# A change to a kernel

A Trainium2 kernel in raw Bass. Each change is traced through the code before it is run; then its result is given, and at the end why.

## The inputs

From the reference program:

~~~python
D_MODEL = 1024
BATCH = 1
SEQ = 512
DEPTH = 2
MLA_HEADS = 8
MLA_NOPE = 64
MLA_ROPE = 32
MLA_V = 64
MLA_Q_RANK = 768
MLA_KV_RANK = 256
DSA_HEADS = 4
DSA_DIM = 64
IDX_HEADS = 8
IDX_DIM = 32
DSA_TOPK_MAX = 256
RET_HEADS = 4
RET_DK = 64
RET_DV = 64
RET_CHUNK = 128
D_FF = 4 * D_MODEL
ROPE_THETA = 10000.0
EPS = 1e-6
Q_BLOCK = 128
MIX_WIDTH = MLA_HEADS * MLA_V + DSA_HEADS * DSA_DIM + RET_HEADS * RET_DV
MLA_COLS = (MLA_Q_RANK, MLA_KV_RANK, MLA_ROPE)
DSA_COLS = (DSA_HEADS * DSA_DIM, DSA_DIM, DSA_DIM, IDX_HEADS * IDX_DIM, IDX_DIM, IDX_HEADS)
RET_COLS = (RET_HEADS * RET_DK, RET_HEADS * RET_DK, RET_HEADS * RET_DV, RET_HEADS * RET_DV)
SPLITS = MLA_COLS + DSA_COLS + RET_COLS
IN_WIDTH = sum(SPLITS)
HEAD_DIM = 64
N_GDN = 6
N_NSA = 6
N_NSA_KV = 2
NSA_REP = N_NSA // N_NSA_KV
N_SB = 4
D_GDN = N_GDN * HEAD_DIM
D_NSA = N_NSA * HEAD_DIM
D_NSA_KV = N_NSA_KV * HEAD_DIM
D_SB = N_SB * HEAD_DIM
D_MIX = D_GDN + D_NSA + D_SB
GDN_CONV = 4
GDN_CHUNK = 64
def setup_inputs(seed=0):
    out = dict(first_inputs(seed))
    for name, value in second_inputs(seed + 1).items():
        if name != "x":
            out[name + "_2"] = value
    return out
def setup_inputs(seed=0):
    import zlib
    import numpy as np
    out = dict(_drawn_inputs(seed))
    spreads = {}
    factors = {'g_q': 6.91,
     'ln_mix_2': 4.99,
     'gdn_norm_2': 25.567,
     'nsa_pe_k_2': 8.0,
     'nsa_norm_2': 64.0,
     'sb_norm_2': 64.0,
     'ln_ffn_2': 7.472,
     'ln_ple_2': 64.0,
     'ple_norm_2': 185.747,
     'ln_final_2': 169.628,
     'nsa_pe_v_2': 8.0}
    for name, (base, spread) in spreads.items():
        noise = np.random.default_rng([zlib.crc32(name.encode()), seed]).standard_normal(out[name].shape)
        drawn = base * np.exp(spread * noise) if base else spread * noise
        out[name] = jnp.asarray(drawn.astype(out[name].dtype))
    for name, factor in factors.items():
        out[name] = (out[name] * factor).astype(out[name].dtype)
    return out
~~~

## The kernel

This version passes the check below. Parts that the changes do not touch are left out, as marked.

~~~python
import math
from contextlib import ExitStack, contextmanager
import numpy as np
import concourse.bass as bass
from concourse import mybir
from concourse.alu_op_type import AluOpType as ALU
F32 = mybir.dt.float32
F32R = mybir.dt.float32r
I32 = mybir.dt.int32
ACT = mybir.ActivationFunctionType
AX = mybir.AxisListType
P = 128
SEQ = 512
TT = SEQ // P
# ... lines 15 to 42 left out
HD = 64
GDN_H, NSA_H, NSA_G, SB_H = 6, 6, 2, 4
# ... lines 45 to 48 left out
N_CMP = (SEQ - CMP_LEN) // CMP_STRIDE + 1
# ... lines 50 to 72 left out
    tiles = rows // P
# ... lines 74 to 99 left out
        self.engine, self.sem, self.count = engine, sem, 0
# ... lines 101 to 108 left out
        self.ps = ctx.enter_context(nc.psum_tensor("ps", [P, 8, BANK], F32))
# ... lines 110 to 118 left out
    def tile(self, name, shape, dt=F32, **where):
        return self.nc.sbuf_tensor(name + self.tag, shape, dt, **where)
# ... lines 121 to 147 left out
        at = {}
# ... lines 149 to 171 left out
class SplitWeights:
    def __init__(self, core, ctx, name, n_chunks, hi_made, lo_made, gain=None, buf=None):
# ... lines 174 to 176 left out
        self.tiles = [0]
# ... lines 178 to 186 left out
    def make_hi(self, act, j):
# ... lines 188 to 192 left out
        src, g, row = self.c.chunk(self.first + j), self.gain.get(j), self.plan[j][0]
        for k in range(self.plan[j][1]):
            if g is None:
                self.c.nc.scalar.copy(self.part(j, 0, k), src[:, k, :]).then_inc(self.hi_made, 1)
# ... lines 197 to 202 left out
        src, g, row = self.c.chunk(self.first + j), self.gain.get(j), self.plan[j][0]
# ... lines 204 to 220 left out
    nc.tensor.matmul(bank, sh, mh, start=start, stop=False)
    nc.tensor.matmul(bank, sh, ml, start=False, stop=False)
    return nc.tensor.matmul(bank, sl, mh, start=False, stop=stop)
def norm_transpose(c, name, src, groups, gain, half, hl, load=None):
    nc = c.nc
    G = len(groups)
# ... lines 227 to 282 left out
def gemm_tokens(c, name, aT, k_tiles, n_chunks, out, add=None, k0=0):
    nc = c.nc
    deep = [q[1][1] for q in c.queue[c.used:]]
    cols, at = [], 0
# ... lines 287 to 295 left out
    with ExitStack() as ctx, c.stage(name, "hi", "lo", "filled", "act_kept", "dve_kept") as (
# ... lines 297 to 324 left out
        def keep(engine, n, scalar):
            _, _, n0, width = w.plan[cols[n][0]]
            for t in range(TT):
# ... lines 328 to 334 left out
                if scalar:
                    nc.scalar.copy(out(t, n0, width), bank).then_inc(act_kept, 1)
# ... lines 337 to 370 left out
def transpose_tiles(c, name, jobs, also_pool=None, also_act=None, first_dve=None, wait_source=None, by_dve=None,
# ... lines 372 to 378 left out
    def halves(i, dst):
# ... lines 380 to 383 left out
    with c.stage(name, "turned", "act_kept", "dve_kept", "made", "acted", goes_on=goes_on) as (
# ... lines 385 to 389 left out
        def kept(engine, i):
            if i in by_dve:
                engine.wait_ge(dve_kept, by_dve.index(i) + 1)
            else:
                engine.wait_ge(act_kept, by_act.index(i) + 1)
# ... lines 395 to 433 left out
        def _(dve):
            if first_dve is not None:
                first_dve(dve, made)
            for i, (src, m, dst, scale) in enumerate(jobs):
                if i in split:
                    dve.wait_ge(act_kept, by_act.index(i) + 1)
# ... lines 440 to 449 left out
def transpose_split(c, name, src, hl, n):
    nc = c.nc
    with c.stage(name, "turned", "his") as (block, turned, his):
# ... lines 453 to 459 left out
        def _(act):
            for k in range(n):
                act.wait_ge(turned, k + 1)
                nc.scalar.copy(hl[:, 0, k, :], c.banks(k)).then_inc(his, 1)
# ... lines 464 to 468 left out
def relu_squared_gemm(c, name, hl, F, u):
    nc = c.nc
    per_chunk, deep = 4, DM // P // 4
    with ExitStack() as ctx:
        r = ctx.enter_context(c.tile(name + "r", [P, 4, SEQ], F32))
        y = ctx.enter_context(c.tile(name + "y", [P, 4, SEQ], F32))
        with c.stage(name, "hi", "lo", "filled", "relu_done", "squared", "his", "los") as (
# ... lines 476 to 501 left out
            def _(act):
                made = 0
                for g in range(F // per_chunk):
# ... lines 505 to 507 left out
                    for b in range(per_chunk):
# ... lines 509 to 516 left out
                        if f:
                            act.wait_ge(squared, f)
                            nc.scalar.copy(u[:, 0, f - 1, :], y[:, (f - 1) % 4, :]).then_inc(his, 1)
                act.wait_ge(squared, F)
                nc.scalar.copy(u[:, 0, F - 1, :], y[:, (F - 1) % 4, :]).then_inc(his, 1)
# ... lines 522 to 543 left out
class TokenSplit:
    def __init__(self, c, hl, src, turned, his, los):
        self.c, self.hl, self.src = c, hl, src
# ... lines 547 to 554 left out
        bank = self.c.banks(2 * t + b).rearrange("p (k n) -> p k n", n=P)
        part = lambda half: self.hl[:, half, 4 * b:4 * b + 4, t * P:(t + 1) * P]
        return bank, part(0), part(1)
    def high(self, act, t):
        for b in range(2):
            bank, hi, _ = self.views(t, b)
            act.wait_ge(self.turned, 2 * t + b + 1)
            self.c.nc.scalar.copy(hi, bank).then_inc(self.his, 1)
# ... lines 563 to 577 left out
        self.ssq, self.rstd, self.junk, self.xn, self.half = scaled or (None,) * 5
    def piece(self, pe, n, j, t):
        w, c = self.w, self.c
        row, kt, _, width = w.plan[j]
# ... lines 582 to 722 left out
        for i, (half, t) in enumerate(pairs_of_tiles(0, 1)):
# ... lines 724 to 733 left out
    def __init__(self, c, ssq, rstd, half, junk, sems, order=(0, 1, 2, 3)):
        self.c, self.ssq, self.rstd, self.half, self.junk, self.order = c, ssq, rstd, half, junk, order
# ... lines 736 to 757 left out
class Projection:
    def __init__(self, c, w, cols, aT, out, sems, free, ready, rstd=None, bank=None, act_tiles=(0, 2)):
        self.c, self.w, self.cols, self.aT, self.out, self.rstd = c, w, cols, aT, out, rstd
        self.bank = bank or (lambda n, t: (n % 2) * TT + t)
# ... lines 762 to 767 left out
        row, kt, _, width = w.plan[j]
# ... lines 769 to 784 left out
    def wait_kept(self, pe, n, t):
        if t in self.act_tiles:
            pe.wait_ge(self.act_kept, len(self.act_tiles) * n + self.act_tiles.index(t) + 1)
        else:
            pe.wait_ge(self.dve_kept, len(self.dve_tiles) * n + self.dve_tiles.index(t) + 1)
# ... lines 790 to 833 left out
class IndexSearch:
# ... lines 835 to 840 left out
    def tile(self, t):
        return self.score[:, SCORE_AT[t]:SCORE_AT[t] + (t + 1) * P]
# ... lines 843 to 845 left out
        both = self.rows[:, :, 0:I_WI].rearrange("p t (h d) -> p t h d", d=IDX_D)
# ... lines 847 to 860 left out
    def keep_queries(self, act, banks):
        act.wait_ge(self.turned, 1)
        self.c.nc.scalar.copy(self.qiT[:, 0, :], self.c.banks(banks[0]))
        self.c.nc.scalar.copy(self.qiT[:, 1, :], self.c.banks(banks[1])).then_inc(self.act_kept, 1)
# ... lines 865 to 1200 left out
class DeltaGates:
    def __init__(self, c, zab, rows, half, qkv, g, a, e, ea, norm, sq, sems):
        self.c, self.zab, self.rows, self.half, self.qkv, self.g = c, zab, rows, half, qkv, g
# ... lines 1204 to 1206 left out
        W = GDN_H * HD
# ... lines 1208 to 1269 left out
    def total(self, dve, t):
        dve.wait_ge(self.squared, t + 1)
        self.c.nc.vector.tensor_reduce(self.norm[:, t, :], self.sq[:, t % 2, :].rearrange("p (h d) -> p h d", d=HD),
                                       AX.X, ALU.add).then_inc(self.summed, 1)
# ... lines 1274 to 1280 left out
    def scale(self, dve):
        nc, H = self.c.nc, GDN_H
# ... lines 1283 to 1288 left out
        nc.vector.tensor_tensor(self.q4, self.q4, wide(self.norm[:, :, 0:H]), ALU.mult).then_inc(self.normed, 1)
        nc.vector.tensor_tensor(self.k4, self.k4, wide(self.norm[:, :, H:]), ALU.mult).then_inc(self.normed, 1)
        nc.vector.tensor_tensor(self.v4, self.v4, wide(self.g["beta"]), ALU.mult).then_inc(self.normed, 1)
def projections_b(c, hl, cols, rows, half, proj, zab, qkv, g, sT, scratch, cos, sin, pos_i, small_loads, end):
# ... lines 1293 to 1302 left out
    with ExitStack() as ctx:
# ... lines 1304 to 1309 left out
        with c.stage("bin", "hi", "lo", "final_meaned", "final_rooted", "final_rows",
# ... lines 1311 to 1401 left out
            def keep_turned_act(act, f):
                act.wait_ge(c_turned, f + 1)
                nc.scalar.copy(*turned_view(f)).then_inc(c_act, 1)
# ... lines 1405 to 1697 left out
class ReluSquared:
# ... lines 1699 to 1723 left out
    def high(self, act, f):
        act.wait_ge(self.squared, self.base + f + 1)
        self.c.nc.scalar.copy(self.u[:, 0, f, :], self.y[:, f % 4, :]).then_inc(self.his, 1)
# ... lines 1727 to 1842 left out
class ConvGate:
# ... lines 1844 to 1880 left out
        cw, a, bank = self.weight(f), self.acc[:, (self.all + f) % 4, :], self.c.banks(f % 8)
# ... lines 1882 to 1902 left out
    def high(self, act, m):
        act.wait_ge(self.timed, self.base + m + 1)
        self.c.nc.scalar.copy(self.u[:, 0, m, :], self.silus[:, m, :]).then_inc(self.his, 1)
# ... lines 1906 to 1935 left out
class LayerTail:
# ... lines 1937 to 1940 left out
        self.ssq, self.rstd, self.junk, self.half, self.row, self.row_dram = ssq, rstd, junk, half, row, row_dram
# ... lines 1942 to 1951 left out
    def high_p(self, act):
        for k in range(2):
            act.wait_ge(self.p_turned, k + 1)
            self.c.nc.scalar.copy(self.pT[:, 0, k, :], self.c.banks(k)).then_inc(self.p_his, 1)
# ... lines 1956 to 1977 left out
        row, kt = w.plan[j][0:2]
# ... lines 1979 to 2090 left out
def out_and_conv_feed_forward(c, mix, hl, cols, rows, half, p_dram, u, acc, silus, ple, pT, ple_row,
# ... lines 2092 to 2095 left out
    with ExitStack() as ctx:
# ... lines 2097 to 2104 left out
        with c.stage("bff", "hi", "lo", "mix_turned", "mix_his", "mix_los", "out_filled", "out_added", "squares",
# ... lines 2106 to 2198 left out
            def _(dve):
# ... lines 2200 to 2207 left out
                for n, parts in enumerate(down[1].parts):
# ... lines 2209 to 2217 left out
def rope(eng, step, x, cos, sin, tmp, heads, half):
    shape = [P, TT, heads, half]
    x1, x2 = x[:, :, :, 0:half], x[:, :, :, half:2 * half]
    cb = cos.unsqueeze(2).broadcast_to(shape)
    sb = sin.unsqueeze(2).broadcast_to(shape)
# ... lines 2223 to 2252 left out
        self.outs_kept, self.q_his, self.q_los, self.sums, self.gated = sems
# ... lines 2254 to 2267 left out
def softmax_attention(c, name, heads, meanwhile=None, beside=None, ready=None, guest=None,
# ... lines 2269 to 2272 left out
    with ExitStack() as ctx:
# ... lines 2274 to 2281 left out
        with c.stage(name, "scores", "maxed", "probs", "turned", "probsT", "outs", "kept", "step", "pool_step",
# ... lines 2283 to 2289 left out
            def _(pe):
                for i in range(U + 4):
                    if i < U:
# ... lines 2293 to 2303 left out
                        for n, (q, k) in enumerate(pairs):
# ... lines 2305 to 2311 left out
                    if 0 <= u < U:
# ... lines 2313 to 2315 left out
                        elif guest is not None:
                            guest.wait_turn(pe)
                        elif front is not None:
                            front.wait_turn(pe, u)
                        for j in range(units[u][1] + 1):
                            ins = nc.tensor.transpose(c.ps[:, 4 + u % 2, j * P:(j + 1) * P],
                                                      p[:, u % 3, j * P:(j + 1) * P], c.ident)
                        ins.then_inc(turned, 1)
                    u = i - 4
                    if 0 <= u < U:
# ... lines 2326 to 2329 left out
                        elif u % TT == 0 and front is not None:
# ... lines 2331 to 2340 left out
            def _(dve):
                step = Steps(dve, step_sem)
                for i in range(U + 5):
                    if i < U:
# ... lines 2345 to 2350 left out
                        nc.vector.tensor_reduce(negmax[:, i % 8:i % 8 + 1], c.ps[:, i % NS, 0:nk],
                                                AX.X, ALU.max, negate=True).then_inc(maxed, 1)
# ... lines 2353 to 2357 left out
                    if 0 <= u < U and u % TT == TT - 1:
                        h = units[u][0]
                        head, w = heads[h], weight[:, h % 2, :]
                        wide = w.unsqueeze(2).broadcast_to([P, TT, HD])
# ... lines 2362 to 2371 left out
            def _(act):
                for i in range(U + 3):
# ... lines 2374 to 2387 left out
                    if 0 <= u < U:
# ... lines 2389 to 2392 left out
                        nc.scalar.copy(pT[:, u % 2, 0:nk], c.ps[:, 4 + u % 2, 0:nk]).then_inc(probsT, 1)
def retention(c, name, qT, kT, v, decay, out, gate, g_ret, var, beside, queries,
# ... lines 2395 to 2397 left out
    with c.stage(name, "dots", "inners", "outs", "kept", "step", "squares", "q_his", "q_los", "sums", "gated",
# ... lines 2399 to 2401 left out
        def _(pe):
            def dot_pairs(k):
# ... lines 2404 to 2409 left out
                for b in range(2):
                    r = slice(HD * b, HD * (b + 1))
# ... lines 2412 to 2414 left out
            def out_of(h):
# ... lines 2416 to 2418 left out
                elif h == 0:
# ... lines 2420 to 2435 left out
        def _(dve):
# ... lines 2437 to 2448 left out
            for h in range(RET_H):
                dve.wait_ge(squares, h + 1)
                nc.vector.tensor_reduce(var[:, :, h], sq[:, h], AX.X, ALU.add).then_inc(sums, 1)
# ... lines 2452 to 2459 left out
        def _(act):
# ... lines 2461 to 2466 left out
            for h in range(RET_H):
# ... lines 2468 to 2470 left out
                nc.scalar.copy(out[:, :, h, :], o).then_inc(kept, 1)
    return kept, q_his, q_los, sums, gated
def group_norm(nc, pool, step, out, gate, sums, half):
    shape = [P, TT, RET_H, HD]
    wide = lambda r: r.unsqueeze(3).broadcast_to(shape)
    step(nc.gpsimd.tensor_scalar(sums, sums, 1.0 / HD, EPS, ALU.mult, ALU.add))
    step(nc.gpsimd.tensor_tensor(sums, sums, half[:, 0:1].unsqueeze(2).broadcast_to([P, TT, RET_H]), ALU.pow))
    step(nc.gpsimd.tensor_tensor(out, out, wide(sums), ALU.mult))
    step(nc.gpsimd.tensor_tensor(out, out, gate, ALU.mult))
def head_norm(c, name, src, heads, gain, dst, half, center=False, gate=None, scratch=None):
    nc = c.nc
    shape = [P, TT, heads, HD]
    with ExitStack() as ctx:
# ... lines 2484 to 2486 left out
        with c.stage(name, "summed", "power", "rstd", "step") as (
                block, summed, power, rstd, step_sem):
            @block.gpsimd
            def _(pool):
# ... lines 2491 to 2493 left out
                nc.gpsimd.tensor_tensor(
                    ssq, ssq, half[:, 0:1].unsqueeze(2).broadcast_to([P, TT, heads]),
                    ALU.pow).then_inc(rstd, 1)
            @block.vector
            def _(dve):
                step = Steps(dve, step_sem)
                z = src
                if center:
                    step(nc.vector.tensor_reduce(mean[:], src, AX.X, ALU.add))
                    step(nc.vector.tensor_scalar(mean[:], mean[:], -1.0 / HD, None, ALU.mult))
                    step(nc.vector.tensor_tensor(y, src, mean[:].unsqueeze(3).broadcast_to(shape), ALU.add))
                    z = y
                step(nc.vector.tensor_tensor(sq, z, z, ALU.mult))
                nc.vector.tensor_reduce(ssq, sq, AX.X, ALU.add).then_inc(summed, 1)
# ... lines 2508 to 2514 left out
                nc.vector.tensor_tensor(dst, sq, ssq.unsqueeze(3).broadcast_to(shape), ALU.mult)
class RotationTables:
# ... lines 2517 to 2522 left out
    def vector(self, dve):
# ... lines 2524 to 2536 left out
        step(nc.vector.tensor_tensor(ang[:], pos[:].unsqueeze(2).broadcast_to(shape),
                                     self.inv.unsqueeze(1).broadcast_to(shape), ALU.mult))
# ... lines 2539 to 2553 left out
def conv_gemm(c, name, hl, widths, taps, weight, acc, silu_out, times=None):
# ... lines 2555 to 2558 left out
    blocks = sum(sizes)
    F, u = times or (blocks, None)
    with ExitStack() as ctx, c.stage(name, "hi", "lo", "filled", "convolved", "silus", "step", "timed",
# ... lines 2562 to 2568 left out
        def _(pe):
            for g, size in enumerate(sizes):
                if starts[g] + size > 8:
                    pe.wait_ge(convolved, starts[g] + size - 8)
                for j in range(g * deep, (g + 1) * deep):
                    row, kt = w.plan[j][0:2]
                    for b in range(size):
                        for k in range(kt):
                            if b == 0:
                                w.wait_tile(pe, j, k)
                            s = slice(b * P, (b + 1) * P)
# ... lines 2580 to 2585 left out
                        elif row + kt == 8:
                            ins.then_inc(filled, 1)
        @block.vector
        def _(dve):
# ... lines 2590 to 2595 left out
            for g, size in enumerate(sizes):
# ... lines 2597 to 2619 left out
            for m in range(max(0, blocks - F - 2), blocks - F):
                low(m)
        @block.scalar
        def _(act):
            def high(m):
                if m >= 0:
                    act.wait_ge(timed, m + 1)
                    nc.scalar.copy(u[:, 0, m, :], silu_out(m)).then_inc(his, 1)
            made = 0
            for g, size in enumerate(sizes):
# ... lines 2630 to 2638 left out
            if F < blocks:
                high(blocks - F - 1)
        if F < blocks:
            @block.gpsimd
            def _(pool):
                pool.wait_ge(silus, F)
                for f in range(F, blocks):
# ... lines 2646 to 2691 left out
class HeadNorm:
    def __init__(self, nc, src, gain, half, sq, ssq, sems):
        self.nc, self.src, self.gain, self.half, self.sq, self.ssq = nc, src, gain, half, sq, ssq
# ... lines 2695 to 2698 left out
    def total(self, dve):
        dve.wait_ge(self.squared, 1)
        self.nc.vector.tensor_reduce(self.ssq, self.sq, AX.X, ALU.add).then_inc(self.summed, 1)
    def weigh(self, dve, t):
        dve.wait_ge(self.summed, 1)
        self.nc.vector.tensor_tensor(self.src[:, t], self.src[:, t], self.gain.broadcast_to([P] + self.shape[2:]),
                                     ALU.mult).then_inc(self.squared, 1)
    def root(self, pool):
        pool.wait_ge(self.summed, 1)
        self.nc.gpsimd.tensor_scalar(self.ssq, self.ssq, 1.0 / HD, EPS, ALU.mult, ALU.add).then_inc(self.powered, 1)
        pool.wait_ge(self.powered, 1)
        self.nc.gpsimd.tensor_tensor(self.ssq, self.ssq, self.half[:, 0:1].unsqueeze(2).broadcast_to(self.shape[0:3]),
                                     ALU.pow).then_inc(self.powered, 1)
    def scale(self, dve):
        dve.wait_ge(self.powered, 2)
        dve.wait_ge(self.squared, 1 + TT)
        self.nc.vector.tensor_tensor(self.src, self.src, self.ssq.unsqueeze(3).broadcast_to(self.shape), ALU.mult)
def delta_inverse(c, name, g, kT, kbT, qT, LT, attnT, dec, X, XT, whole, Y, M, norm_of, z4, z_gain, fade_keys):
    nc = c.nc
    H = GDN_H
    sizes = [2, 4, 8, 16, 32, 64]
    units = [(s, h) for s in sizes for h in range(H)]
    U, both = len(units), len(units) - H
    sl = [slice(t * P, (t + 1) * P) for t in range(TT)]
    four = lambda m: m.unsqueeze(1).broadcast_to([P, TT, P])
    by4 = lambda a: a.rearrange("p (t n) -> p t n", t=TT)
    W = TT * HD
    low, high = slice(0, HD), slice(HD, P)
# ... lines 2727 to 2732 stand in the diff
                 "powered") as (
            block, rows, row_masked, decays, dots, decayed, LT_made, cleared, cut, started, turned, X_kept, Ys, Y_kept,
            Zs, masked, XT_grown, M_turned, X_grown, *norm_sems):
        norm = norm_of(norm_sems)
# ... lines 2737 to 2745 stand in the diff
                if h >= 2:
                    pe.wait_ge(X_kept, h - 1)
                turn(6 + h % 2, XT[:, h, :]).then_inc(turned, 1)
            for h in range(H):
                b, pair = HD * (h % 2), h // 2
                if h >= 2:
                    pe.wait_ge(decays, h - 1)
                for t in range(TT):
                    ins = nc.tensor.matmul(c.ps[:, h % 2, sl[t]], g["gcum"][:, t, h:h + 1].broadcast_to([P, P]),
                                           c.ident, start=True, stop=True)
                ins.then_inc(rows, 1)
                if h >= 2:
                    pe.wait_ge(LT_made, h - 1)
                for bank, rhs in ((2, kbT), (4, qT)):
                    for t in range(TT):
                        ins = nc.tensor.matmul(c.ps[:, bank + h % 2, sl[t]], kT[b:b + HD, pair, sl[t]],
                                               rhs[b:b + HD, pair, sl[t]], start=True, stop=True)
                ins.then_inc(dots, 1)
                if h >= 3:
                    turn_start(h - 3)
            for h in range(H - 3, H):
                turn_start(h)
            for i in range(U + 4):
# ... lines 2769 to 2775 stand in the diff
                        pe.wait_ge(Y_kept, i - 1)
# ... lines 2777 to 2790 stand in the diff
                    s, h = units[u]
                    pe.wait_ge(Y_kept, u + 1)
                    if u >= 2:
# ... lines 2794 to 2807 stand in the diff
                    pe.wait_ge(masked, m + 1)
                    if m >= 2:
                        pe.wait_ge(X_grown, m - 1)
                    turn(4 + m % 2, M[:, m % 8, :]).then_inc(M_turned, 1)
        @block.scalar
        def _(act):
            def keep_start(h):
                act.wait_ge(turned, h + 1)
                nc.scalar.copy(X[:, h, :], c.ps[:, 6 + h % 2, 0:W]).then_inc(X_kept, 1)
            for h in range(H):
                act.wait_ge(row_masked, h + 1)
                if h >= 2:
                    act.wait_ge(decayed, h - 1)
                for t in range(TT):
                    ins = nc.scalar.activation(dec[:, h % 2, sl[t]], c.ps[:, h % 2, sl[t]], ACT.Exp,
                                               bias=g["minus_g"][:, t, h:h + 1])
                ins.then_inc(decays, 1)
                if h >= 3:
                    keep_start(h - 3)
            for h in range(H - 3, H):
                keep_start(h)
            for i, (s, h) in enumerate(units):
# ... lines 2830 to 2841 stand in the diff
                dve.wait_ge(rows, h + 1)
                r = by4(c.banks(h % 2))
                nc.vector.tensor_tensor(r, r, four(c.cst("inclT")), ALU.add).then_inc(row_masked, 1)
            mask_rows(0)
            for h in range(H):
                if h + 1 < H:
                    mask_rows(h + 1)
                dve.wait_ge(decays, h + 1)
                dve.wait_ge(dots, h + 1)
                d = dec[:, h % 2, :]
# ... lines 2852 to 2868 stand in the diff
                            dve.wait_ge(M_turned, i - 7)
                        nc.vector.tensor_tensor(by4(M[:, i % 8, :]), by4(c.ps[:, 2 + i % 2, 0:W]),
                                                c.cst(f"high{s}").unsqueeze(1).broadcast_to([P, TT, HD]), ALU.mult
                                                ).then_inc(masked, 1)
                m = i - 2
                if 0 <= m < both:
                    h = units[m][1]
                    dve.wait_ge(M_turned, m + 1)
                    if m < H:
                        dve.wait_ge(X_kept, m + 1)
                    else:
                        dve.wait_ge(X_grown, m - H + 1)
                    nc.vector.tensor_tensor(X[:, h, :], X[:, h, :], c.ps[:, 4 + m % 2, 0:W], ALU.add
                                            ).then_inc(X_grown, 1)
                if i == 6:
                    norm.square(dve)
                if i == 9:
                    norm.total(dve)
                if 11 <= i < 11 + TT:
                    norm.weigh(dve, i - 11)
                if i == 18:
                    norm.scale(dve)
        @block.gpsimd
        def _(pool):
            nc.gpsimd.memset(whole4[high, :, :, low], 0.0).then_inc(cleared, 1)
            pool.wait_ge(cleared, 1)
            for i in range(TT):
                fade_keys(pool, i)
            for h in range(H):
                xt = by4(XT[:, h, :])
                pool.wait_ge(cut, h + 1)
                nc.gpsimd.tensor_tensor(xt, xt, c.cst("ident64").unsqueeze(1).broadcast_to([P, TT, HD]), ALU.add
# ... lines 2901 to 2903 left out
            for i, (s, h) in enumerate(units):
                if i == 14:
                    norm.root(pool)
                if 20 <= i < 20 + TT:
                    t = i - 20
                    nc.gpsimd.tensor_tensor(z4[:, t], z4[:, t], z_gain.broadcast_to([P, H, HD]), ALU.mult)
                if s == HD:
                    continue
                pool.wait_ge(masked, i + 1)
                if i >= H:
                    pool.wait_ge(XT_grown, i - H + 1)
                else:
                    pool.wait_ge(started, i + 1)
                nc.gpsimd.tensor_tensor(XT[:, h, :], XT[:, h, :], M[:, i % 8, :], ALU.add).then_inc(XT_grown, 1)
def delta_scan(c, name, g, XT, attnT, qeT, vb, minus_wT, vn, out, z4, half):
    nc = c.nc
    H = GDN_H
    A = H // 2
    sl = [slice(t * P, (t + 1) * P) for t in range(TT)]
    own = lambda h: slice(h * HD, (h + 1) * HD)
    two = lambda pair: slice(pair * P, (pair + 1) * P)
    halves = [(slice(b * HD, (b + 1) * HD), b) for b in range(2)]
    with ExitStack() as ctx:
        sb = lambda n, s: ctx.enter_context(c.tile(name + n, s, F32))
        S, faded = sb("S", [P, 2, A, P]), sb("faded", [P, A, HD])
        sq, ssq = sb("sq", [P, 2, H, HD]), sb("ssq", [P, TT, H])
        with c.stage(name, "ws", "ws_kept", "news", "news_kept", "outs", "outs_kept", "grown", "states", "cleared",
# ... lines 2931 to 2934 left out
            def _(pe):
                for pair in range(A):
                    for h in (2 * pair, 2 * pair + 1):
                        b = HD * (h % 2)
                        for t in range(TT):
                            ins = nc.tensor.matmul(c.ps[b:b + HD, pair, sl[t]], g["kbe"][:, t, own(h)],
                                                   XT[:, h, sl[t]], start=True, stop=True)
                    ins.then_inc(ws, 1)
                for t in range(TT):
# ... lines 2944 to 2948 left out
                    for pair in range(A):
# ... lines 2950 to 2952 left out
                        for h in (2 * pair, 2 * pair + 1):
                            ins = nc.tensor.matmul(c.ps[:, new, own(h)], XT[:, h, sl[t]], vb[:, t, own(h)],
# ... lines 2955 to 2959 left out
                    if t < TT - 1:
                        for h in range(H):
# ... lines 2962 to 2976 left out
            def _(act):
# ... lines 2978 to 2980 left out
                for t in range(TT):
                    o = c.ps[:, (4, 7)[t % 2], 0:H * HD].rearrange("p (h d) -> p h d", d=HD)
# ... lines 2983 to 2986 left out
                    nc.scalar.copy(out[:, t], o).then_inc(outs_kept, 1)
            def wide(t):
                return ssq[:, t, :].unsqueeze(2).broadcast_to([P, H, HD])
            @block.gpsimd
            def _(pool):
                nc.gpsimd.memset(S[:], 0.0).then_inc(cleared, 1)
                for t in range(TT):
# ... lines 2994 to 2997 left out
                    nc.gpsimd.tensor_tensor(ssq[:, t, :], ssq[:, t, :], half[:, 0:H], ALU.pow).then_inc(powered, 1)
# ... lines 2999 to 3005 left out
            def _(dve):
                by_pair = g["etot"].rearrange("p t (a b) -> p t a b", b=2)
                def total(t):
                    dve.wait_ge(squared, t + 1)
                    nc.vector.tensor_reduce(ssq[:, t, :], sq[:, t % 2], AX.X, ALU.add).then_inc(summed, 1)
                dve.wait_ge(cleared, 1)
                for t in range(TT):
# ... lines 3013 to 3015 left out
                    nc.vector.tensor_copy(vn[:, t % 2, :], c.ps[:, (3, 6)[t % 2], 0:H * HD]).then_inc(news_kept, 1)
# ... lines 3017 to 3027 left out
                    if t >= 1:
                        for r, b in halves:
                            ins = nc.vector.tensor_tensor(
                                faded[r], S[r, t % 2, :, r], by_pair[r, t, :, b].unsqueeze(2).broadcast_to([HD, A, HD]),
# ... lines 3032 to 3037 left out
                    for r, b in halves:
# ... lines 3039 to 3045 left out
class CompressedTail:
# ... lines 3047 to 3049 left out
    def __init__(self, c, tiles, work, queries, gates, out, score_at, sems, wait_kept):
# ... lines 3051 to 3053 left out
        (self.scores, self.step_sem, self.centred, self.exps, self.masked, self.p_turned, self.p_kept, self.outs,
# ... lines 3055 to 3071 left out
    def tensor(self, pe, i):
        c, nc = self.c, self.c.nc
        for a, at in enumerate(self.turned_at):
            if i == at:
                pe.wait_ge(self.masked, 1)
                if a:
                    pe.wait_ge(self.outs_kept, a)
                for t in range(TT):
                    ins = nc.tensor.transpose(c.ps[0:2 * NW, self.BANK, t * P:(t + 1) * P],
                                              self.s[:, a, t].rearrange("p b n -> p (b n)"), c.ident)
# ... lines 3082 to 3090 left out
    def scalar(self, act, i):
        nc = self.c.nc
        if i in self.HIGH_AT:
            self.queries.high(act, 2 + self.HIGH_AT.index(i)).then_inc(self.q_his, 1)
# ... lines 3095 to 3097 left out
        for a, at in enumerate(self.turned_at):
            if i == at:
                act.wait_ge(self.p_turned, a + 1)
                nc.scalar.copy(self.pT[:, a, :], self.c.ps[0:2 * NW, self.BANK, :]).then_inc(self.p_kept, 1)
# ... lines 3102 to 3104 left out
    def by_tile(self, m):
        return m.rearrange("p (t n) -> p t n", n=N_CMP).unsqueeze(2).broadcast_to([P, TT, 2, N_CMP])
    def vector(self, dve, i):
# ... lines 3108 to 3113 left out
        if i in self.LOW_AT:
            self.query_low(dve, 2 + self.LOW_AT.index(i))
        if i == self.ADD_AT:
            dve.wait_ge(self.scores, 1)
            dve.wait_ge(self.padded, 3)
            for a in range(NSA_H // 2):
                bank, at = self.score_at(a)
                ins = nc.vector.tensor_tensor(
                    self.s[:, a, :, :, 0:N_CMP], c.ps[:, bank, at:at + TT * 2 * NW].rearrange(
                        "p (t b n) -> p t b n", t=TT, b=2)[:, :, :, 0:N_CMP], self.by_tile(c.cst("cmp_neg")), ALU.add)
            step(ins)
        if i == self.LEAST_AT:
            step(nc.vector.tensor_reduce(self.each, self.flat, AX.X, ALU.max))
            nc.vector.tensor_tensor(self.flat, self.flat, self.each.unsqueeze(2).broadcast_to(wide),
                                    ALU.subtract).then_inc(self.centred, 1)
        if i == self.SEEN_AT:
            dve.wait_ge(self.exps, 1)
            for a in range(NSA_H // 2):
                ins = nc.vector.tensor_tensor(self.s[:, a, :, :, 0:N_CMP], self.s[:, a, :, :, 0:N_CMP],
                                              self.by_tile(c.cst("cmp_seen")), ALU.mult)
            ins.then_inc(self.masked, 1)
        if i == self.SUM_AT:
            dve.wait_ge(self.masked, 1)
            step(nc.vector.tensor_reduce(self.each, self.flat, AX.X, ALU.add))
# ... lines 3138 to 3142 left out
        for a, at in enumerate(self.turned_at):
            if i == at + 3:
                dve.wait_ge(self.outs, a + 1)
                nc.vector.tensor_tensor(self.out[:, :, 2 * a:2 * a + 2, :], c.banks(self.BANK).rearrange(
                    "p (t b d) -> p t b d", t=TT, b=2), self.st[:, a].unsqueeze(3).broadcast_to([P, TT, 2, HD]),
                                        ALU.mult).then_inc(self.outs_kept, 1)
                dve.wait_ge(self.outs_kept, a + 1)
def turned_and_compressed(c, name, turns, pads, w2, pe_tiles, kv2T, qT, queries, gates, out, mask_product, ctx):
# ... lines 3151 to 3154 left out
    H, G, N = NSA_H, NSA_G, N_CMP
# ... lines 3156 to 3159 left out
    A = H // 2
# ... lines 3161 to 3168 left out
    with c.stage(name, "turned", "act_kept", "dve_kept", "pe_here", "biased", "silus", "small", "small_kept",
                 "scores", "step", "centred", "exps", "masked", "p_turned", "p_kept", "outs", "outs_kept", "padded", "q_his", "q_los",
                 goes_on=True) as (
            block, turned, act_kept, dve_kept, pe_here, biased, silus, small, small_kept, scores, step_sem, centred,
            exps, masked, p_turned, p_kept, outs, outs_kept, padded, q_his, q_los):
        def wait_kept(engine, i):
            if i in by_dve:
                engine.wait_ge(dve_kept, by_dve.index(i) + 1)
            else:
                engine.wait_ge(act_kept, by_act.index(i) + 1)
        work = kv2T[:].rearrange("p i g n -> p (i g n)")
        tail = CompressedTail(c, (s[:], st[:], pT, vc),
# ... lines 3181 to 3183 left out
                              (scores, step_sem, centred, exps, masked, p_turned, p_kept, outs, outs_kept, padded,
                               q_his, q_los, pe_here, small_kept), wait_kept)
        def own_half(f):
            return slice(HD * (f % 2), HD * (f % 2 + 1))
        def halves(i):
# ... lines 3189 to 3194 left out
        def _(pool):
            for at, pad in enumerate([kc[:], vc[:], s[:]] + pads):
# ... lines 3197 to 3203 left out
        def _(pe):
            def turn(i):
# ... lines 3206 to 3208 left out
                for t in range(TT):
                    part, twice = src(t)
                    dst = c.ps[:, i % 4, t * P:(t + 1) * P]
                    if twice:
                        for r in (0, HD):
                            ins = nc.tensor.matmul(dst[r:r + HD], part, c.ident, start=True, stop=True)
                    else:
                        ins = nc.tensor.transpose(dst, part, c.ident)
# ... lines 3217 to 3261 left out
        def _(act):
            def keep(i):
                act.wait_ge(turned, i + 1)
                if i in split:
                    ins = nc.scalar.copy(turns[i][1].hi, c.ps[:, i % 4, :])
                else:
                    for dst, src in halves(i):
# ... lines 3269 to 3272 left out
            def silu(i):
                act.wait_ge(c.chunk_used, first + i + 1)
                nc.scalar.copy(bias[:, i:i + 1], hid_ps[i][:, 0, NB - 1:NB]).then_inc(biased, 1)
# ... lines 3276 to 3294 left out
        def _(dve):
            def keep(i):
                dve.wait_ge(turned, i + 1)
                if i in split:
                    dve.wait_ge(act_kept, by_act.index(i) + 1)
# ... lines 3300 to 3304 left out
                else:
                    for dst, src in halves(i):
# ... lines 3307 to 3313 left out
            for a, b in zip(mask_product, (c.ident, c.causal)):
# ... lines 3315 to 3318 left out
            def spread(dst, src):
                for at, group in dst:
                    n = at.shape[1]
                    ins = nc.vector.tensor_copy(at, src[:, group].unsqueeze(1).broadcast_to(
# ... lines 3323 to 3327 left out
            for b in range(2):
                r, ones = slice(HD * b, HD * (b + 1)), group_of(b).index(1)
# ... lines 3330 to 3336 left out
            for b in range(2):
                r, ones = slice(NW * b, NW * b + N), group_of(b).index(1)
# ... lines 3339 to 3346 left out
def stick_breaking(c, name, qT, kT, v, out, other):
# ... lines 3348 to 3350 left out
    with ExitStack() as ctx:
# ... lines 3352 to 3356 left out
        xo, gain, half = other
# ... lines 3358 to 3360 left out
        with c.stage(name, "squared", "summed", "powered", "hidden", "dots", "masked", "act_step", "logs", "softs", "suffix", "sums", "joined", "weights",
                     "outs", "kept") as (block, squared, summed, powered, hidden, dots, masked, act_step, logs, softs, suffix, sums, joined,
                                         weights, outs, kept):
            @block.tensor
            def _(pe):
                for i in range(U + 8):
                    if i < U:
                        h, j = units[i]
                        b, pair = HD * (h % 2), h // 2
                        if i >= 4:
                            pe.wait_ge(masked, i - 3)
# ... lines 3372 to 3376 left out
                    if 0 <= u < U:
# ... lines 3378 to 3382 left out
                        ins = nc.tensor.matmul(bank, c.cst("minus_from"), sp_[:, h % 2, j, 0:SEQ - j * P],
# ... lines 3384 to 3412 left out
            def _(act):
                nc.scalar.preload_act_table_set("natural_log_exp_and_others")
                for i in range(U + 3):
                    if i < U:
# ... lines 3417 to 3419 left out
                        act.wait_ge(masked, i + 1)
# ... lines 3421 to 3436 left out
            def _(dve):
                nc.vector.tensor_copy(hide[:, 0:P], c.cst("strictT")).then_inc(hidden, 1)
                nc.vector.memset(hide[:, P:], 0.0).then_inc(hidden, 1)
                dve.wait_ge(hidden, 2)
                for i in range(U + 3):
                    if i < U:
# ... lines 3443 to 3446 left out
                        nc.vector.tensor_tensor(z[:, i % 3, 0:w], c.ps[:, i % 4, 0:w], hide[:, 0:w],
                                                ALU.add).then_inc(masked, 1)
# ... lines 3449 to 3467 left out
                    if 4 <= i < 4 + TT:
                        t = i - 4
                        dve.wait_ge(squared, t + 1)
                        nc.vector.tensor_reduce(ssq[:, t], sq[:, t], AX.X, ALU.add).then_inc(summed, 1)
# ... lines 3472 to 3536 left out
        same = here // (2 * s) == there // (2 * s)
# ... lines 3538 to 3546 left out
        where, at = {}, 0
# ... lines 3548 to 3552 left out
def first_block(c, d, cst, layers=DEPTH):
# ... lines 3554 to 3558 left out
    half = cst("half")
# ... lines 3560 to 3578 left out
def first_layer(c, gains, g_ret, tables, decay, half, first_loads, late_load, last):
# ... lines 3580 to 3585 left out
    with ExitStack() as ctx2:
# ... lines 3587 to 3592 left out
        with ExitStack() as ctx3:
# ... lines 3594 to 3614 left out
            def centre_values(dve, done, i):
                rv = heads(A_RV, RET_H, RET_D)
                if i == 8:
                    nc.vector.tensor_reduce(vsum[:], rv, AX.X, ALU.add).then_inc(done, 1)
# ... lines 3619 to 3690 left out
    at, where = 0, {}
# ... lines 3692 to 3699 left out
def second_block(c, d, cst, pos_i, layers=DEPTH):
    c.cst, c.tag = cst, ""
    half = cst("half")
# ... lines 3703 to 3805 left out
def gated_delta(c, mix, zab, qkv, g, rows, half):
    nc = c.nc
    W = GDN_H * HD
# ... lines 3809 to 3811 left out
    with ExitStack() as ctx:
# ... lines 3813 to 3821 left out
        for src, dst in ((qkv[:, :, W:2 * W], kT), (qkv[:, :, 0:W], qT), (g["kb"], kbT), (g["qe"], qeT)):
# ... lines 3823 to 3837 left out
        LT, attnT, XT = (work[:, 6 * i:6 * i + 6, :] for i in (0, 1, 3))
# ... lines 3839 to 3844 left out
        with ExitStack() as ctx1:
            sb1 = lambda n, s: ctx1.enter_context(c.tile("b_" + n, s, F32))
            sq, ssq = sb1("sbsq", [P, TT, SB_H, HD])[:], sb1("sbssq", [P, TT, SB_H])[:]
            delta_inverse(c, "dinv", g, kT, kbT, qT, LT, attnT, dec, half_X, half_XT, XT,
                          packed(hT[:, 0:2, :], 4), packed(hT[:, 2:6, :], 8),
                          lambda sems: HeadNorm(nc, out_s, rows["sb_norm"].unsqueeze(1), half, sq, ssq, sems), z4,
# ... lines 3851 to 3853 left out
def program(nc, d, out):
# ... lines 3855 to 3857 left out
    with ctx:
        c = Core(nc, ctx)
        pos = c.sb("pos_i", [P, TT], I32)
        for which, where in (("a", where_a), ("b", where_b)):
            with nc.sbuf_tensor("const_" + which, [P, width(where)], F32) as ct:
                cst = lambda n, ct=ct, where=where: ct[:, where[n][0]:where[n][1]]
# ... lines 3864 to 3938 left out
~~~

## The check

Each version is built for the chip and then run in the instruction-level simulator with its race detector on. The run must end, and the outputs must be finite and agree with the reference within bounds. A version can fail by a data race, a semaphore race, a deadlock, NaN or inf, wrong values, a read of memory that it has not written, or a refusal by the build. The simulator fills memory that was never written with NaN and refuses most reads of bytes that still belong to an earlier tile.

## Change 1, to the kernel above

~~~diff
--- before.py
+++ after.py
@@ -2727,6 +2727,9 @@
     halves = (low, high)
     ps = lambda bank, t, r: c.ps[r, bank, t * HD:(t + 1) * HD]
     tile = lambda a, t, r: a[r, t * HD:(t + 1) * HD]
+    swapped = lambda t, r: (2 * (t // 2) + halves.index(r), halves[t % 2])
+    blocks = [(t + b, halves[(b + d) % 2]) for t in range(0, TT, 2) for d in range(2) for b in range(2)]
+    two_by_two = lambda a: a.rearrange("p (t b n) -> p t b n", b=2, n=HD)
     LT4, whole4 = (a.rearrange("p h (t n) -> p h t n", t=TT) for a in (LT, whole))
     with c.stage(name, "rows", "row_masked", "decays", "dots", "decayed", "LT_made", "cleared", "cut", "started", "turned",
                  "X_kept", "Ys", "Y_kept", "Zs", "masked", "XT_grown", "M_turned", "X_grown", "squared", "summed",
@@ -2737,9 +2740,8 @@
         @block.tensor
         def _(pe):
             def turn(bank, src):
-                for t in range(TT):
-                    for r in halves:
-                        ins = nc.tensor.matmul(ps(bank, t, r), tile(src, t, r), c.ident[r, r], start=True, stop=True)
+                for a in range(0, W, P):
+                    ins = nc.tensor.transpose(c.ps[:, bank, a:a + P], src[:, a:a + P], c.ident)
                 return ins
             def turn_start(h):
                 pe.wait_ge(started, h + 1)
@@ -2769,7 +2771,7 @@
                 if i < U:
                     s, h = units[i]
                     if i < H:
-                        pe.wait_ge(X_kept, i + 1)
+                        pe.wait_ge(X_kept, H if i % 2 else i + 1)
                     else:
                         pe.wait_ge(X_grown, i - H + 1)
                     if i >= 2:
@@ -2777,14 +2779,13 @@
                     else:
                         pe.wait_ge(decays, H)
                         pe.wait_ge(LT_made, H)
-                    for t in range(TT):
+                    for t, r in blocks:
                         if s < HD:
-                            for r in halves:
-                                ins = nc.tensor.matmul(ps(i % 2, t, r), LT4[r, h, t, r], tile(X[:, h, :], t, r),
-                                                       start=True, stop=True)
-                        else:
-                            ins = nc.tensor.matmul(ps(i % 2, t, high), LT4[low, h, t, high], tile(X[:, h, :], t, low),
-                                                   start=True, stop=True)
+                            ins = nc.tensor.matmul(ps(6 * (i % 2) + halves.index(r), t // 2, halves[t % 2]),
+                                                   LT4[r, h, t, r], tile(X[:, h, :], t, r), start=True, stop=True)
+                        elif r == low:
+                            ins = nc.tensor.matmul(ps(6 * (i % 2), t // 2, halves[t % 2]), LT4[low, h, t, high],
+                                                   tile(X[:, h, :], t, low), start=True, stop=True)
                     ins.then_inc(Ys, 1)
                 u = i - 2
                 if 0 <= u < U:
@@ -2794,14 +2795,14 @@
                         pe.wait_ge(masked, u - 1)
                     if u >= H:
                         pe.wait_ge(XT_grown, u - H + 1)
-                    for t in range(TT):
+                    for t, r in blocks:
+                        at = swapped(t, r)
                         if s < HD:
-                            for r in halves:
-                                ins = nc.tensor.matmul(ps(2 + u % 2, t, r), tile(Y[:, u % 4, :], t, r),
-                                                       tile(XT[:, h, :], t, r), start=True, stop=True)
-                        else:
-                            ins = nc.tensor.matmul(ps(2 + u % 2, t, low), tile(Y[:, u % 4, :], t, high),
-                                                   tile(XT[:, h, :], t, high), start=True, stop=True)
+                            ins = nc.tensor.matmul(ps(2 + u % 2, *at), tile(Y[:, u % 4, :], *at),
+                                                   tile(XT[:, h, :], *at), start=True, stop=True)
+                        elif r == high:
+                            ins = nc.tensor.matmul(ps(2 + u % 2, *at), tile(Y[:, u % 4, :], *at),
+                                                   tile(XT[:, h, :], *at), start=True, stop=True)
                     ins.then_inc(Zs, 1)
                 m = i - 4
                 if 0 <= m < both:
@@ -2830,12 +2831,16 @@
                 act.wait_ge(Ys, i + 1)
                 if i >= 4:
                     act.wait_ge(Zs, i - 3)
-                r = slice(0, P) if s < HD else high
-                nc.scalar.copy(Y[r, i % 4, :], c.ps[r, i % 2, 0:W]).then_inc(Y_kept, 1)
-                if s == HD:
+                if s < HD:
+                    nc.scalar.copy(Y[:, i % 4, :].rearrange("p (t b n) -> p b t n", b=2, n=HD),
+                                   c.ps[:, 6 * (i % 2):6 * (i % 2) + 2, 0:P].rearrange("p b (t n) -> p b t n", n=HD)).then_inc(Y_kept, 1)
+                else:
+                    nc.scalar.copy(two_by_two(Y[:, i % 4, :])[:, :, 1, :],
+                                   c.ps[:, 6 * (i % 2), 0:P].rearrange("p (t n) -> p t n", n=HD)).then_inc(Y_kept, 1)
                     act.wait_ge(XT_grown, i - H + 1)
-                    for r in halves:
-                        nc.scalar.copy(whole4[r, h, :, r], by4(XT[r, h, :]))
+                    for b, r in enumerate(halves):
+                        for a, half in enumerate(halves):
+                            nc.scalar.copy(whole4[r, h, a::2, r], two_by_two(XT[half, h, :])[:, :, b, :])
         @block.vector
         def _(dve):
             def mask_rows(h):
@@ -2852,17 +2857,22 @@
                 nc.vector.tensor_tensor(LT[:, h, :], c.banks(2 + h % 2), d, ALU.mult).then_inc(decayed, 1)
                 nc.vector.tensor_tensor(attnT[:, h, :], c.banks(4 + h % 2), d, ALU.mult).then_inc(LT_made, 1)
                 dve.wait_ge(LT_made, h + 1)
-                for r in halves:
-                    ins = nc.vector.tensor_tensor(by4(XT[r, h, :]), LT4[r, h, :, r],
-                                                  c.cst("high1")[r].unsqueeze(1).broadcast_to([HD, TT, HD]), ALU.mult)
+                for b, r in enumerate(halves):
+                    for a, half in enumerate(halves):
+                        ins = nc.vector.tensor_tensor(
+                            two_by_two(XT[half, h, :])[:, :, b, :], LT4[r, h, a::2, r],
+                            c.cst("high1")[r].unsqueeze(1).broadcast_to([HD, TT // 2, HD]), ALU.mult)
                 ins.then_inc(cut, 1)
             for i in range(U + 2):
                 if i < U:
                     s, h = units[i]
                     dve.wait_ge(Zs, i + 1)
                     if s == HD:
-                        nc.vector.tensor_scalar(whole4[low, h, :, high], by4(c.ps[low, 2 + i % 2, 0:W]), -1.0, None,
-                                                ALU.mult).then_inc(masked, 1)
+                        for a, half in enumerate(halves):
+                            ins = nc.vector.tensor_scalar(whole4[low, h, a::2, high],
+                                                          two_by_two(c.ps[half, 2 + i % 2, 0:W])[:, :, 1, :], -1.0, None,
+                                                          ALU.mult)
+                        ins.then_inc(masked, 1)
                     else:
                         if i >= 8:
                             dve.wait_ge(XT_grown, i - 7)
~~~

### Trace

1. The hunks in order.
 - Setup adds `swapped`, `blocks` and `two_by_two`, which are index helpers only.
 - `turn` becomes two 128×128 transposes into one bank, replacing eight 64×64 products.
 - The Y wait for odd `i < H` becomes `X_kept >= H`.
 - The Y products move from banks 0/1 to the pair 0,1 (even `i`) or 6,7 (odd `i`).
 - The Z products keep banks 2/3 but use swapped block places.
 - ACT copies Y out of two banks and assembles `whole4` in four copies.
 - DVE writes XT in four cuts and the last `whole4` corner in two operations.

2. Is the new XT layout consistent from its first write? The cut writes `two_by_two(XT[half, h, :])[:, :, b, :]` from `LT4[r, h, a::2, r]`. With a=0, b=1, blocks t=0 and 2 of the high half go to partitions 0-63, column tiles 1 and 3. With a=1, b=0, blocks t=1 and 3 of the low half go to partitions 64-127, column tiles 0 and 2. So block (t,b) sits at half t%2, tile 2(t//2)+b, exactly `swapped(t, r)`. The four cuts together cover all 128×256 words, so nothing stays unwritten. Shapes are [64,2,64] on output, first input and `high1` broadcast.

3. Are the cut's operands legal? Both SBUF inputs start at partition `r`; only the output starts at `half`. The Trainium skill's Vector rule concerns two SBUF inputs in different quadrants, and here they agree. A different output quadrant only makes an instruction held. `cut` is incremented by the fourth operation. Vector's queue is strict FIFO, and GpSimd waits `cut >= h + 1`.

4. Does `turn` give X the layout that Y needs? For a=0 the source has block (0,0) at low/tile 0, (0,1) at low/tile 1, (1,0) at high/tile 0, (1,1) at high/tile 1. Transposing 128×128 sends partition half t%2 to column tile t%2 and column tile b to partition half b. X therefore holds block (t,b) transposed at half b, tile t, which is the unchanged `tile(X[:, h, :], t, r)`. M lies in XT's layout, so `turn(4 + m % 2, M[...])` adds correctly to X. The two transposes write columns 0-127 and 128-255, all of `0:W`.

5. Y products, i=0, s=2. `blocks` runs (0,low),(1,high),(0,high),(1,low),(2,low),(3,high),(2,high),(3,low), all eight. The low row tile writes bank 0 and the high row tile bank 1; output half is t%2, column tile t//2. Could two row tiles meet in one bank and quadrant? Bank index is `6 * (i % 2) + halves.index(r)`, so each bank belongs to one row tile. Stationary and moving operands both start at `r`.

6. Are banks 0,1 free at i=0? The PE waits `decays >= H` and `LT_made >= H` for i<2, so every row mask and exponential reading banks 0/1 is finished. Are 6,7 free at i=1? `turn_start` filled them and ACT empties them with `X_kept`. Odd i now waits `X_kept >= H`, so all six copies are done. For i=3 and 5 the same wait holds, and i=7 follows in PE order. Even i=2 touches only 0,1.

7. Can the stronger wait deadlock? All six `turn_start` calls stand before the loop on PE, and ACT's `keep_start` needs `row_masked`, `decayed` and `turned` only, all from work before this loop. `X_kept` reaches 6 without any Y. No cycle forms.

8. Reuse of the pair: i=2 waits `Y_kept >= 1`, i=3 waits 2, i=35 waits 34. The ACT read of unit i-2 is complete before the pair is overwritten, while unit i-1 uses the other pair. No PE write and ACT read share a bank and quadrant.

9. The Y copy reads `c.ps[:, 0:2, 0:P]` as [128, b, t, 64] and writes `"p (t b n) -> p b t n"`, also [128,2,2,64]. Value (bank b, column t', half p) lands at tile 2t'+b, half p, which is `swapped`. Three free dimensions fit the 4-D operand, and the skill's details page allows one instruction to read several PSUM banks. The slot wait `Zs >= i - 3` remains.

10. Z products: `tile(Y, *at)` and `tile(XT, *at)` share start half t%2, and the output has that same half. So in bank 2+u%2 the low row tile writes partitions 0-63 and the high one 64-127. These are different quadrants, which the PSUM page says do not collide. Earlier readers: `masked >= u - 1` for u≥2, `LT_made >= H` before u=0. The result has XT's layout, as M needs. The `high{s}` mask and `ident64` are broadcast over tiles by partition. Their build lines are left out; each half must hold the same 64-row pattern, because every block, in either half, solves the same strictly triangular form with the same `s`.

11. Last size, s=64, units 30 to 35. Y uses only r == low: `LT4[low, h, t, high]` with X(t, low), into bank 0 or 6, tile t//2, half t%2. ACT writes `two_by_two(Y)[:, :, 1, :]`, tiles 1 and 3. Z uses r == high, so `at` names tile 2(t//2)+1: just the tiles written. Unwritten Y tiles are not touched. `ins` is the last issued product in both loops, and PE completes in order, so `Ys` and `Zs` are sound.

12. The corner: DVE reads `two_by_two(c.ps[half, 2 + i % 2, 0:W])[:, :, 1, :]` and writes `whole4[low, h, a::2, high]`. Tiles 1 and 3 of half a are blocks t=a, a+2. The value is (X22 L21 X11) transposed, negated, as before. Half 1 is read at partition 64 and written at 0, a 64-partition move with 32-aligned starts and one PSUM tensor input. The skill's held rule treats input and output quadrants separately, so differing starts are admitted. `masked` fires after the second operation.

13. The diagonal: ACT writes `whole4[r, h, a::2, r]` from half a, tiles b and 2+b, which are blocks (a,b) and (a+2,b). It runs after `act.wait_ge(XT_grown, i - H + 1)`, the last growth of that head, and GpSimd skips s == HD. These bytes are disjoint from DVE's corner and from the cleared corner.

14. Names: `half` and `blocks` are new locals; `delta_inverse` takes no `half`, and the stage's `block` is distinct. The slice `a::2` on an access pattern gives step 2, count 2, for both a; an ordinary stepped slice.

15. Weighing: layout, banks, waits and counts close. The riskiest new access is Y's odd pair in banks 6,7 against the X start copies, closed by `pe.wait_ge(X_kept, H if i % 2 else i + 1)`. What remains is some doubt over the partition-shifting copies and stepped slices at build time. The forecast is a pass.

Verdict before the run: it passes the check (chance of passing: 87 in 100).

### Result

The version passed the check. It also gave the right result on a Trainium2 chip.

## Why change 1 passed

A near version failed with a data race:

~~~text
PsumBankConflict: PSUM bank conflict (core 0): PE WRITE(ps) and the earlier PE WRITE(ps) both use PSUM bank 0, partitions 0-31, and nothing orders them: the earlier instruction is PE instruction #8093 and engine PE is only synchronized with PE instructions through #8088. PSUM collision: two Tensor Engine matmuls from different row tiles (stationary operands at SBUF partitions 0 and 64, tiling mode 64x64) write the same PSUM bank quadrant (partitions 0-63 and 0-63) without ordering. The PE array runs different row tiles of one tiling mode concurrently; on trn2 this is NRT error 1004 (PSUM_COLLISION) at 4 or more fp32 columns per matmul and silently wrong sums at 1-2 columns.
[cut]
~~~

From that version to this one (the hunks that bear on the fault; one other is left out):

~~~diff
--- before.py
+++ after.py
@@ -2772,5 +2772,5 @@
                     s, h = units[i]
                     if i < H:
-                        pe.wait_ge(X_kept, i + 1)
+                        pe.wait_ge(X_kept, H if i % 2 else i + 1)
                     else:
                         pe.wait_ge(X_grown, i - H + 1)
@@ -2782,8 +2782,8 @@
                     for t, r in blocks:
                         if s < HD:
-                            ins = nc.tensor.matmul(ps(i % 2, *swapped(t, r)), LT4[r, h, t, r],
-                                                   tile(X[:, h, :], t, r), start=True, stop=True)
+                            ins = nc.tensor.matmul(ps(6 * (i % 2) + halves.index(r), t // 2, halves[t % 2]),
+                                                   LT4[r, h, t, r], tile(X[:, h, :], t, r), start=True, stop=True)
                         elif r == low:
-                            ins = nc.tensor.matmul(ps(i % 2, *swapped(t, high)), LT4[low, h, t, high],
+                            ins = nc.tensor.matmul(ps(6 * (i % 2), t // 2, halves[t % 2]), LT4[low, h, t, high],
                                                    tile(X[:, h, :], t, low), start=True, stop=True)
                     ins.then_inc(Ys, 1)
@@ -2802,5 +2802,5 @@
                                                    tile(XT[:, h, :], *at), start=True, stop=True)
                         elif r == high:
-                            ins = nc.tensor.matmul(ps(2 + u % 2, t, low), tile(Y[:, u % 4, :], *at),
+                            ins = nc.tensor.matmul(ps(2 + u % 2, *at), tile(Y[:, u % 4, :], *at),
                                                    tile(XT[:, h, :], *at), start=True, stop=True)
                     ins.then_inc(Zs, 1)
@@ -2833,8 +2833,9 @@
                     act.wait_ge(Zs, i - 3)
                 if s < HD:
-                    nc.scalar.copy(Y[:, i % 4, :], c.ps[:, i % 2, 0:W]).then_inc(Y_kept, 1)
+                    nc.scalar.copy(Y[:, i % 4, :].rearrange("p (t b n) -> p b t n", b=2, n=HD),
+                                   c.ps[:, 6 * (i % 2):6 * (i % 2) + 2, 0:P].rearrange("p b (t n) -> p b t n", n=HD)).then_inc(Y_kept, 1)
                 else:
-                    nc.scalar.copy(two_by_two(Y[:, i % 4, :])[:, :, 1, :], two_by_two(c.ps[:, i % 2, 0:W])[:, :, 1, :]
-                                   ).then_inc(Y_kept, 1)
+                    nc.scalar.copy(two_by_two(Y[:, i % 4, :])[:, :, 1, :],
+                                   c.ps[:, 6 * (i % 2), 0:P].rearrange("p (t n) -> p t n", n=HD)).then_inc(Y_kept, 1)
                     act.wait_ge(XT_grown, i - H + 1)
                     for b, r in enumerate(halves):
~~~

The easiest place to break is the Y product. In the new layout block (t,r) is read from partitions of half `r`, so it runs in row tile `r`, but its result must land in half t%2. Both row tiles therefore write the same output half. The line that keeps this right is `ps(6 * (i % 2) + halves.index(r), t // 2, halves[t % 2])`: the bank carries `r`, so each bank has one row tile, and the ACT copy gathers the two banks into Y.

The near version wrote `ps(i % 2, *swapped(t, r))`. For i=0, (0,low) and (0,high) both go to bank 0, partitions 0-63, from row tiles 0 and 64. That is the conflict in the message; these two products are the likely pair, since it names no source line. The deciding rule, in the message and the Trainium skill's PSUM page, is that different row tiles of one tiling mode may not write one bank quadrant unordered; PE queue order does not help.

Before the change, `ps(i % 2, t, r)` gave each row tile its own half. The odd pair in banks 6 and 7 needs `X_kept` at `H`, since `turn_start` fills those banks. The near version's last Z product, `ps(2 + u % 2, t, low)`, has the same shape of fault (read from the code; the message shown names bank 0 only); `*at` removes it.

The trace in hindsight. The forecast was right. Step 5 decided it: it asked whether two row tiles can meet in one bank and quadrant, and closed it with the bank index. Step 10 did the same for Z, and steps 6 and 8 covered the reuse of banks 0, 1, 6 and 7. Recounted: eight blocks, units 30 to 35 for s=64, `Y_kept` 34 at i=35, and `XT_grown` 25 at i=30 all hold. Step 10 rested on left-out lines for the `high{s}` and `ident64` patterns, which the right result settles. The closing doubt about partition-shifting copies and stepped slices at build time is settled by the pass and the chip run. Step 15 named the banks 6 and 7 reuse as riskiest; the near run broke at the row tiles of step 5.

To carry over. When a change moves blocks between partition halves so that a matmul's output half no longer follows its operand half, list for each PSUM bank and quadrant the row tiles of one tiling mode that write it, and require one row tile per bank, distinct quadrants, or between them a wait that covers the earlier product or an explicit drain. A freshly borrowed bank also needs a wait for its former readers.
